# A change to a kernel

A Trainium2 kernel in Tile. Each change is traced through the code before it is run; then its result is given, and at the end why.

## The inputs

From the reference program:

~~~python
D_MODEL = 1024
BATCH = 1
SEQ = 128
DEPTH = 2
DEC_BATCH = 1
DEC_SEQ = 256
PAST_LEN = 128
GRID_W = 64
N_MOD = 9
FFN_DIM = 2816
EPS = 1e-6
GLA_HEADS = 4
GLA_DK = 64
GLA_DV = 128
GLA_GATE_RANK = 16
GLA_TAU = 16.0
GLA_CHUNK = 64
FN_GROUPS = 4
FN_CH = 128
SWA_HEADS = 16
SWA_KV_HEADS = 4
SWA_GROUP = SWA_HEADS // SWA_KV_HEADS
SWA_HD = 64
WINDOW = 128
ATTN_BLOCK = 128
ROPE_BASE = 10000.0
GLA_QK = GLA_HEADS * GLA_DK
GLA_V = GLA_HEADS * GLA_DV
FN_W = FN_GROUPS * FN_CH
L0_SPLITS = (GLA_QK, 2 * GLA_QK, 2 * GLA_QK + GLA_V, 2 * GLA_QK + 2 * GLA_V,
             2 * GLA_QK + 2 * GLA_V + GLA_GATE_RANK, 2 * GLA_QK + 2 * GLA_V + 2 * GLA_GATE_RANK)
L0_IN_DIM = L0_SPLITS[-1] + FN_W
L0_MIX = GLA_V + FN_W
SWA_Q = SWA_HEADS * SWA_HD
SWA_KV = SWA_KV_HEADS * SWA_HD
L1_IN_DIM = SWA_Q + 2 * SWA_KV
kernel_name = "hybrid_diffusion_gla_fnet_swa_step"
_drawn_inputs = setup_inputs
def setup_inputs(seed: int = 0) -> dict:
    key = jax.random.key(seed)
    ks = jax.random.split(key, 32)
    D = D_MODEL
    n = lambda k, shape, s: jax.random.normal(k, shape, jnp.float32) * s
    return {
        "x_prompt": n(ks[0], (BATCH, SEQ, D), 1.0),
        "x_sample": n(ks[1], (DEC_BATCH, DEC_SEQ, D), 1.0),
        "state_l0_gla_fwd": n(ks[2], (DEC_BATCH, GLA_HEADS, GLA_DK, GLA_DV), 0.3),
        "state_l0_gla_bwd": n(ks[3], (DEC_BATCH, GLA_HEADS, GLA_DK, GLA_DV), 0.3),
        "cache_l1_k": n(ks[4], (DEC_BATCH, PAST_LEN, SWA_KV_HEADS, SWA_HD), 1.0),
        "cache_l1_v": n(ks[5], (DEC_BATCH, PAST_LEN, SWA_KV_HEADS, SWA_HD), 1.0),
        "c": n(ks[6], (DEC_BATCH, D), 1.0),
        "c_ctx": n(ks[7], (D,), 1.0),
        "mod_w": n(ks[8], (DEPTH, D, N_MOD * D), 0.5 * D ** -0.5),
        "mod_b": n(ks[9], (DEPTH, N_MOD * D), 0.02),
        "norm_g": 1.0 + n(ks[10], (DEPTH, 3, D), 0.05),
        "ffn_w1": n(ks[11], (DEPTH, 2, D, FFN_DIM), D ** -0.5),
        "ffn_w3": n(ks[12], (DEPTH, 2, D, FFN_DIM), D ** -0.5),
        "ffn_w2": n(ks[13], (DEPTH, 2, FFN_DIM, D), FFN_DIM ** -0.5),
        "l0_w_in": n(ks[14], (D, L0_IN_DIM), D ** -0.5),
        "l0_w_gf": n(ks[15], (GLA_GATE_RANK, GLA_QK), GLA_GATE_RANK ** -0.5),
        "l0_b_gf": n(ks[16], (GLA_QK,), 0.1),
        "l0_w_gb": n(ks[17], (GLA_GATE_RANK, GLA_QK), GLA_GATE_RANK ** -0.5),
        "l0_b_gb": n(ks[18], (GLA_QK,), 0.1),
        "l0_g_head": 1.0 + n(ks[19], (GLA_DV,), 0.05),
        "l0_w_out": n(ks[20], (L0_MIX, D), L0_MIX ** -0.5),
        "l1_w_in": n(ks[21], (D, L1_IN_DIM), D ** -0.5),
        "l1_sink": n(ks[22], (SWA_KV_HEADS, SWA_GROUP), 0.5),
        "l1_w_out": n(ks[23], (SWA_Q, D), SWA_Q ** -0.5),
        "final_g": 1.0 + n(ks[24], (D,), 0.05),
    }
def setup_inputs(seed=0):
    import zlib
    import numpy as np
    out = dict(_drawn_inputs(seed))
    spreads = {}
    factors = {'state_l0_gla_fwd': 8.0,
     'state_l0_gla_bwd': 8.0,
     'cache_l1_k': 3.722,
     'cache_l1_v': 2.997,
     'l0_g_head': 8.0,
     'l1_sink': 47.719}
    for name, (base, spread) in spreads.items():
        noise = np.random.default_rng([zlib.crc32(name.encode()), seed]).standard_normal(out[name].shape)
        drawn = base * np.exp(spread * noise) if base else spread * noise
        out[name] = __import__('jax').numpy.asarray(drawn.astype(out[name].dtype))
    for name, factor in factors.items():
        out[name] = (out[name] * factor).astype(out[name].dtype)
    return out
~~~

## The kernel

This version passes the check below. Parts that the changes do not touch are left out, as marked.

~~~python
from contextlib import ExitStack
import numpy as np
import concourse.bass as bass
import concourse.tile as tile
from concourse import mybir
from concourse._compat import with_exitstack
F32 = mybir.dt.float32
F32R = mybir.dt.float32r
BF16 = mybir.dt.bfloat16
AF = mybir.ActivationFunctionType
ALU = mybir.AluOpType
AX = mybir.AxisListType
PSUM = bass.MemoryType.PSUM
P = 128
D = 1024
KD = D // P
TP, TS = 128, 256
T = TP + TS
FF = 2816
NFT = FF // P
NMOD = 9
EPS = 1e-6
TAU = 16.0
HD = 64
GROUPS = ((0, 0, TP), (1, TP, T))
TM = T + 2
TX = T + 4
TH = T + 16
MORE = {1: 2, 2: 3}
TURN = {3: 2, 5: 3}
LAG = 3
MOD_PACE = ((2, 0), (34, 42), (38, 42), (45, 48), (50, 48), (112, 120), (123, 120), (150, 128))
PSC = 0.125
NP_COLS = dict(modb=(0, 144), ng=(144, 192), fg=(192, 200), cc=(200, 216), bg=(216, 220), gh=(220, 221), sink=(221, 237))
NPAR = 237
@with_exitstack
def trunk(ctx, tc, a):
    nc = tc.nc
    act, dve, pool, pe = nc.scalar, nc.vector, nc.gpsimd, nc.tensor
    const = ctx.enter_context(tc.tile_pool(name="const", bufs=1))
    res = ctx.enter_context(tc.tile_pool(name="res", bufs=1))
    wts = ctx.enter_context(tc.tile_pool(name="wts", bufs=2))
    tmp = ctx.enter_context(tc.tile_pool(name="tmp", bufs=2))
    pso = ctx.enter_context(tc.tile_pool(name="pso", bufs=2, space=PSUM))
    psp = ctx.enter_context(tc.tile_pool(name="psp", bufs=3, space=PSUM))
    def one_bank(name):
        return pso.tile([P, 512], F32, tag="one", name=name)
    def two_banks(name):
        return psp.tile([P, 2, 512], F32, tag="two", name=name)
    def f(ap):
        return ap.bitcast(F32)
# ... lines 52 to 54 left out
    def after(ins, dep, reason="activation table runs"):
        tc.add_manual_dep(
            ins, dep.name,
            mybir.DependencyInfo(mybir.DependencyClass.NoSync, mybir.DependencyReason.DATA),
            reason=reason,
        )
    def actf(out, in_, func, kind, **kw):
        if table["set"] != kind:
            load = act.preload_act_table_set(sets[kind]).ins
            for dep in table["run"]:
                after(load, dep)
            table.update(set=kind, load=load, run=[])
        i = act.activation(out, in_, func, **kw)
        after(i.ins, table["load"])
        table["run"].append(i.ins)
        return i
    par = const.tile([P, NPAR], F32, name="par")
    nc.scalar.dma_start(par, a["params"])
    ident = const.tile([P, P], F32, name="ident")
    nc.scalar.dma_start(ident, a["ident"])
    x = res.tile([P, KD, T], F32, name="x")
    hh = res.tile([P, KD, TH], F32R, name="hh")
    hl = res.tile([P, KD, T], F32R, name="hl")
    def pcol(key):
        lo, hi = NP_COLS[key]
        return par[:, lo:hi]
    ones = const.tile([P, P], F32, name="ones")
    dve.memset(ones, 1.0 / D)
    ones_h = const.tile([P, P], F32, name="ones_h")
    dve.memset(ones_h, 1.0 / (P * 64))
    eps = const.tile([P, 1], F32, name="eps")
    dve.memset(eps, EPS)
    one = const.tile([P, 1], F32, name="one")
    dve.memset(one, 1.0)
    cs = const.tile([P, KD, 32], F32, name="cs")
    dve.memset(cs, 0.0)
    actf(cs[:, :, 0:2], pcol("cc").rearrange("p (c k) -> p k c", c=2), AF.Silu, "silu")
    mods = [[const.tile([P, KD, 2], F32, name=f"mods{l}_{v}") for v in range(NMOD)] for l in range(2)]
    def mod_fix(l, v, d0, d1):
        m = mods[l][v][:, d0:d1]
        if v % 3 == 1:
            g = pcol("ng")[:, (l * 3 + v // 3) * KD + d0 : (l * 3 + v // 3) * KD + d1]
            dve.scalar_tensor_tensor(
                m, m, 1.0, g.unsqueeze(2).broadcast_to([P, d1 - d0, 2]), op0=ALU.add, op1=ALU.mult
            )
        elif v in (2, 8):
            dve.tensor_scalar(m, m, 0.5, None, op0=ALU.mult)
    ready = {(0, 0), (0, 1)}
    def mod_bias(l, v):
        mb = pcol("modb")[:, (l * NMOD + v) * KD : (l * NMOD + v + 1) * KD]
        dve.tensor_tensor(mods[l][v], mods[l][v], mb.unsqueeze(2).broadcast_to([P, KD, 2]), op=ALU.add)
        mod_fix(l, v, 0, KD)
        ready.add((l, v))
    at = {"load": 0, "split": 0, "take": 0}
    cb = const.tile([P, 2, D], F32, name="cb")
    junk = const.tile([P, D], F32, name="junk")
    def mod_dots():
        for n in range(2, 2 * NMOD):
            l, v = divmod(n, NMOD)
            for d in range(KD):
                raw = wts.tile([P, D], F32, tag="modw", name=f"modw{l}_{v}_{d}", bufs=3)
# ... lines 116 to 126 left out
    done = [0]
    def pump():
        want = np.interp(at["take"], *zip(*MOD_PACE))
        while done[0] < want:
            next(dots)
            done[0] += 1
    def need(l, v):
        while (l, v) not in ready:
            next(dots)
            done[0] += 1
        return mods[l][v]
    def rsqrt(mean, n, name):
        lnv = tmp.tile([P, n], F32, tag="rs1", name=f"lnv_{name}", bufs=1)
        actf(lnv, mean, AF.Ln, "exp", bias=eps)
        r0 = tmp.tile([P, n], F32, tag="rs2", name=f"r0_{name}")
        by_act = actf(r0, lnv, AF.Exp, "exp", scale=-0.5).ins
        u = tmp.tile([P, n], F32, tag="rs3", name=f"u_{name}", bufs=1)
        dve.scalar_tensor_tensor(u, mean, EPS, r0, op0=ALU.add, op1=ALU.mult)
        dve.scalar_tensor_tensor(u, u, -0.5, r0, op0=ALU.mult, op1=ALU.mult)
        by_dve = dve.scalar_tensor_tensor(r0, u, 1.5, r0, op0=ALU.add, op1=ALU.mult).ins
        pace["rsqrt"] = (by_act, by_dve)
        return r0
    class Norm:
        def __init__(self, name):
            self.name, self.n = name, 0
            self.ssq = res.tile([P, T], F32, tag="ssq", name=f"ssq_{name}")
        def add(self, d):
            if self.n == 0:
                act.activation(self.ssq, x[:, d], AF.Square)
            else:
                sq = tmp.tile([P, T], F32, tag="sq", name=f"sq_{self.name}_{d}")
                act.activation(sq, x[:, d], AF.Square)
                pool.tensor_tensor(self.ssq, self.ssq, sq, op=ALU.add)
            self.n += 1
        def finish(self):
            mean = one_bank(f"mean_{self.name}")[:, :T]
            pe.matmul(mean, lhsT=ones, rhs=self.ssq, start=True, stop=True)
            self.r = rsqrt(mean, T, self.name)
    def split(hi, lo, src, behind=None):
        i = act.copy(hi, src).ins
        pace["last"] = dve.tensor_tensor(lo, src, f(hi), op=ALU.subtract).ins
        if behind:
            after(i, behind[0], "the norm before later weights")
            after(pace["last"], behind[1], "the norm before later weights")
    class Feed(Norm):
        def __init__(self, l, n):
            super().__init__(f"n{l}{n}")
            self.l, self.i = l, 3 * n
        def shifts(self, d0, d1):
            b = need(self.l, self.i)[:, d0:d1]
            need(self.l, self.i + 1)
            split(hh[:, d0:d1, T:TM], hh[:, d0:d1, TM:TX], b)
        def feed(self, d):
            sc = mods[self.l][self.i + 1][:, d]
            for c, t0, t1 in GROUPS:
                act.mul(hh[:, d, t0:t1], x[:, d, t0:t1], sc[:, c : c + 1])
                dve.scalar_tensor_tensor(
                    hl[:, d, t0:t1], x[:, d, t0:t1], sc[:, c : c + 1], f(hh[:, d, t0:t1]), op0=ALU.mult, op1=ALU.subtract
                )
    class Last(Norm):
        def __init__(self):
            super().__init__("final")
            self.rest, self.means = [], []
        def add(self, d):
            if d < KD - 1:
                super().add(d)
                return
            sq = tmp.tile([P, T], F32, tag="sq", name=f"sq_final_{d}")
            for c, t0, t1 in GROUPS:
                act.activation(sq[:, t0:t1], x[:, d, t0:t1], AF.Square)
            self.rest.append(sq)
        def feed(self, d):
            g = pcol("fg")[:, d : d + 1]
            if d < KD - 1:
                act.mul(x[:, d], x[:, d], g)
            else:
                dve.tensor_scalar(x[:, d], x[:, d], g, None, op0=ALU.mult)
        def finish(self):
            terms = [self.ssq] + self.rest
            for c, t0, t1 in GROUPS:
                mean = one_bank(f"mean_final{c}")[:, : t1 - t0]
                for n, t in enumerate(terms):
                    i = pe.matmul(mean, lhsT=ones, rhs=t[:, t0:t1], start=(n == 0), stop=(n == len(terms) - 1))
                    after(i.ins, pace["product"], "the last products before the means")
                self.means.append(mean)
        def put(self, c, t0, t1, pieces):
            r = rsqrt(self.means[c], t1 - t0, f"final{c}")
            for n, (d0, d1) in enumerate(pieces):
                xs = x[:, d0:d1, t0:t1]
                dve.tensor_tensor(xs, xs, r.unsqueeze(1).broadcast_to([P, d1 - d0, t1 - t0]), op=ALU.mult)
                (nc.sync, nc.scalar)[n % 2].dma_start(a["yT"][:, d0:d1, t0:t1], xs)
    stream = []
    def plan():
        def out(w, nk, key):
            i = 0
            for s in range(4):
                for k0 in range(0, nk, KD):
                    n = min(KD, nk - k0)
                    stream.append(((key, s, k0), w[:, i * 256 : (i + n) * 256], 256))
                    i += n
        def cols(src, key):
            stream.append((key, src, P))
        for l in range(2):
# ... lines 230 to 247 left out
    def load_to(n):
        while at["load"] < min(n, len(stream)):
            i = at["load"]
            src = stream[i][1]
            raws[i] = wts.tile([P, src.shape[-1]], F32, tag="raw", name=f"raw{i}", bufs=3)
            nc.sync.dma_start(raws[i], src)
            at["load"] += 1
    def split_to(n):
        while at["split"] < min(n, len(stream)):
# ... lines 257 to 261 left out
            for h in range(0, w, 1024):
                e = min(1024, w - h)
                hi = wts.tile([P, e], F32R, tag="whi", name=f"whi{i}_{h}", bufs=4)
                lo = wts.tile([P, e], F32R, tag="wlo", name=f"wlo{i}_{h}", bufs=4)
                split(hi, lo, raw[:, h : h + e], pace["rsqrt"] if i == 3 else None)
                parts_of[i].append((hi.rearrange("p (k m) -> p k m", m=m), lo.rearrange("p (k m) -> p k m", m=m)))
            at["split"] += 1
    def take(key, ahead=True):
        i = at["take"]
        assert stream[i][0] == key, (stream[i][0], key)
        if ahead:
            split_to(i + 2)
            load_to(i + 4)
        at["take"] += 1
        return parts_of.pop(i)
    def mm3(out, wh, wl, mh, ml, start, stop):
        first = pe.matmul(out, lhsT=wh, rhs=mh, start=start, stop=False)
        pe.matmul(out, lhsT=wh, rhs=ml, start=False, stop=False)
        pace["product"] = pe.matmul(out, lhsT=wl, rhs=mh, start=False, stop=stop).ins
        return first
    def mm3x(out, wh, wl, k):
        first = pe.matmul(out[:, :TX], lhsT=wh, rhs=hh[:, k, :TX], start=(k == 0), stop=False)
        pe.matmul(out[:, :T], lhsT=wh, rhs=hl[:, k], start=False, stop=False)
        pe.matmul(out[:, :TM], lhsT=wl, rhs=hh[:, k, :TM], start=False, stop=(k == KD - 1))
        return first
    def products(pp, u, by_tile=False):
        for m, k in [(m, k) for k in range(KD) for m in range(2)] if by_tile else [(m, k) for m in range(2) for k in range(KD)]:
            wh, wl = u[m]
            mm3x(pp[:, m], wh[:, k], wl[:, k], k)
    def shifted(pp, name):
        wb = tmp.tile([P, 2, 2], F32, tag="wb", name=f"{name}_wb")
        dve.reduce_sum(wb, pp[:, :, T:TX].rearrange("p a (h c) -> p a c h", h=2), axis=AX.X)
        return wb
    def spread(dst, pp, feed, name):
        wb = shifted(pp, name)
        dve.tensor_tensor(dst, pp[:, :, :T], feed.r.unsqueeze(1).broadcast_to([P, 2, T]), op=ALU.mult)
        for c, t0, t1 in GROUPS:
            dve.tensor_tensor(
                dst[:, :, t0:t1], dst[:, :, t0:t1], wb[:, :, c : c + 1].broadcast_to([P, 2, t1 - t0]), op=ALU.add
            )
    def project(key, feed, dst, name, pp=None):
        u = take(key)
        pp = two_banks(name) if pp is None else pp
        products(pp, u)
        spread(dst, pp, feed, name)
        pump()
    def project_out(nk, parts, l, v, nxt, name, shared=False, order=None):
        gate = need(l, v)
        def finish(acc, s, m):
            d = 2 * s + m
            for c, t0, t1 in GROUPS:
                dve.scalar_tensor_tensor(
                    x[:, d, t0:t1], acc[:, m, t0:t1], gate[:, d, c : c + 1], x[:, d, t0:t1], op0=ALU.mult, op1=ALU.add
                )
            nxt.add(d)
            if not shared:
                nxt.feed(d)
        for s in range(4):
            acc = two_banks(f"{name}_acc{s}")
            for k0 in range(0, nk, KD):
                n = min(KD, nk - k0)
                u = take((name, s, k0))
                ks = sorted(range(n), key=order.index) if order and s < 3 else range(n)
                end = k0 + n == nk
                apart = isinstance(nxt, Last) and s == 3 and end
                for m, k in [(m, k) for m in range(2) for k in ks] if apart else [(m, k) for k in ks for m in range(2)]:
                    mh, ml = parts(k0 + k)
                    wh, wl = u[k // 4]
                    cols = slice(m * P, m * P + P)
                    last = end and k == ks[-1]
                    mm3(acc[:, m, :T], wh[:, k % 4, cols], wl[:, k % 4, cols], mh, ml, k0 == 0 and k == ks[0], last)
                    if apart and last:
                        finish(acc, s, m)
                pump()
            if not apart:
                for m in range(2):
                    finish(acc, s, m)
        if shared:
            for d in range(KD):
                nxt.feed(d)
    def ffn(l, fi, feed, make_next, begun=()):
        name = f"ffn{l}{fi}"
        with tc.tile_pool(name=f"g_{name}", bufs=1) as gp:
            gh = gp.tile([P, NFT, T], F32R, name=f"gh_{name}")
            gl = gp.tile([P, NFT, T], F32R, name=f"gl_{name}")
            def combine(ft, pp):
                e = tmp.tile([P, 2, T], F32, tag="ev", name=f"{name}_e{ft}")
                dve.tensor_tensor(e, pp[:, :, :T], feed.r.unsqueeze(1).broadcast_to([P, 2, T]), op=ALU.mult)
                wb = shifted(pp, f"{name}{ft}")
                for c, t0, t1 in GROUPS:
                    actf(e[:, 0, t0:t1], e[:, 0, t0:t1], AF.Silu, "silu", bias=wb[:, 0, c : c + 1])
                    dve.scalar_tensor_tensor(
                        e[:, 1, t0:t1], e[:, 1, t0:t1], wb[:, 1, c : c + 1], e[:, 0, t0:t1], op0=ALU.add, op1=ALU.mult
                    )
                split(gh[:, ft], gl[:, ft], e[:, 1])
            waiting = []
            for ft in range(NFT):
                if ft < len(begun):
                    pp = begun[ft]
                else:
                    u = take(("w13", l, fi, ft))
                    pp = two_banks(f"{name}_p{ft}")
                    products(pp, u, ft == 0)
                waiting.append((ft, pp))
                if ft == 0:
                    continue
# ... lines 368 to 377 left out
    def next_feed(l, n):
        def make():
            feed = Feed(l, n)
            feed.shifts(0, KD)
            return feed
        return make
    def mixer_gla_fnet(l, feed, make_next):
        with tc.tile_pool(name="mix0", bufs=1) as mp, tc.tile_pool(name="mix0w", bufs=2) as mw:
            cst = {}
            for key, shape in (("cs_p", [P, 2, P]), ("cs_s", [P, 2, 2, P]), ("cc", [P, 256]), ("mask", [P, 256]),
                               ("rmask", [P, T]), ("wg", [32, 2, 256]), ("s0f", [P, 2, P]), ("s0b", [P, 2, P])):
                cst[key] = mp.tile(shape, F32, name=f"c_{key}")
                nc.scalar.dma_start(cst[key], a[key])
            gh8 = mp.tile([P, 1], F32, name="gh8")
            dve.tensor_scalar(gh8, pcol("gh"), PSC, None, op0=ALU.mult)
            qk = mp.tile([P, 2, 2, T], F32, tag="qk", name="qk")
# ... lines 394 to 401 left out
            lr = mp.tile([32, T], F32, name="lr")
            dve.tensor_tensor(lr, pl[:32, :T], feed.r[:32], op=ALU.mult)
            for c, t0, t1 in GROUPS:
                dve.tensor_scalar(
                    lr[:, t0:t1], lr[:, t0:t1], pl[:32, T + c : T + c + 1], pl[:32, TM + c : TM + c + 1], op0=ALU.add, op1=ALU.add
                )
            spread(qk[:, 0], pp, feed, "in0_0")
            pump()
            project(("in0", 1), feed, qk[:, 1], "in0_1")
            qd, ki, dec = {}, {}, {}
            kt = mp.tile([P, 3, 2, 2, P], F32, name="kt")
            ke = {}
            for dr in range(2):
                for pr in range(2):
                    nm = f"{dr}{pr}"
                    z = one_bank(f"z{nm}")[:, :T]
                    pe.matmul(z, lhsT=cst["wg"][:, dr, pr * P : pr * P + P], rhs=lr, start=True, stop=True)
                    bias = pcol("bg")[:, 2 * dr + pr : 2 * dr + pr + 1]
                    az = tmp.tile([P, T], F32, tag="sq", name=f"az{nm}")
                    act.activation(az, z, AF.Abs, bias=bias)
                    mz = tmp.tile([P, T], F32, tag="rs2", name=f"mz{nm}")
                    dve.tensor_scalar(mz, z, bias, 0.0, op0=ALU.add, op1=ALU.min)
                    actf(az, az, AF.Exp, "exp", scale=-1.0)
                    actf(az, az, AF.Ln, "exp", bias=one)
                    dve.tensor_tensor(mz, mz, az, op=ALU.subtract)
                    b = tmp.tile([P, T], F32, tag="sq", name=f"b{nm}")
                    rv = slice(None, None, -1) if dr else slice(None)
                    dve.tensor_tensor_scan(b[:, rv], cst["rmask"], mz[:, rv], 0.0, op0=ALU.mult, op1=ALU.add)
                    b6 = b.rearrange("p (c t) -> p c t", c=6)
                    bl = b6[:, :, 0:1] if dr else b6[:, :, 63:64]
                    df = mw.tile([P, T], F32, tag="ke", name=f"df{nm}")
                    pool.tensor_tensor(df.rearrange("p (c t) -> p c t", c=6), bl.broadcast_to([P, 6, 64]), b6, op=ALU.subtract)
                    qd[dr, pr] = mp.tile([P, T], F32, name=f"qd{nm}")
                    actf(qd[dr, pr], b, AF.Exp, "exp", scale=1.0 / TAU)
                    e6 = qd[dr, pr].rearrange("p (c t) -> p c t", c=6)
                    dec[dr, pr] = mp.tile([P, 6], F32, name=f"dec{nm}")
                    dve.tensor_copy(dec[dr, pr], e6[:, :, 0] if dr else e6[:, :, 63])
                    dve.tensor_tensor(qd[dr, pr], qk[:, 0, pr], qd[dr, pr], op=ALU.mult)
                    ki[dr, pr] = mp.tile([P, T], F32, name=f"ki{nm}")
                    actf(ki[dr, pr], b, AF.Exp, "exp", scale=-1.0 / TAU)
                    dve.tensor_tensor(ki[dr, pr], qk[:, 1, pr], ki[dr, pr], op=ALU.mult)
                    actf(df, df, AF.Exp, "exp", scale=1.0 / TAU)
                    pool.tensor_tensor(df, qk[:, 1, pr], df, op=ALU.mult)
                    ke[dr, pr] = df
            def turn_keys(dr):
                for pr in range(2):
                    pt = one_bank(f"ket{dr}{pr}")[:, :T]
                    for t in range(3):
                        pe.transpose(pt[:, t * P : t * P + P], ke[dr, pr][:, t * P : t * P + P], ident)
                    act.copy(kt[:, :, dr, pr], pt.rearrange("p (t k) -> p t k", t=3))
            v = mp.tile([P, 3, 512], F32, name="v0")
            def turn_values(i, vt):
                pf = two_banks(f"vt{i}").rearrange("p a b -> p (a b)")
                for t in range(3):
                    for m in range(2):
                        o = (2 * t + m) * P
                        pe.transpose(pf[:, o : o + P], vt[:, m, t * P : t * P + P], ident)
                act.copy(v[:, :, i * 256 : i * 256 + 256], pf[:, :768].rearrange("p (t m) -> p t m", t=3))
            sg = mp.tile([P, 4, T], F32, name="sg")
            for i in range(2):
                project(("og", i), feed, sg[:, 2 * i : 2 * i + 2], f"og{i}")
                actf(sg[:, 2 * i : 2 * i + 2], sg[:, 2 * i : 2 * i + 2], AF.Silu, "silu")
            uu, vts = [], []
            for i in range(2):
                vts.append(tmp.tile([P, 2, T], F32, tag="ev", name=f"vT{i}"))
                project(("v0", i), feed, vts[i], f"v0_{i}")
                turn_keys(i)
            def channels(i):
                uu.append(tmp.tile([P, 2, T], F32, tag="ev", name=f"u{i}"))
                project(("u0", i), feed, uu[i], f"u0_{i}")
            st = mp.tile([P, 6, 2, P], F32, tag="qk", name="states")
            s_in = {(0, 2): cst["s0f"], (1, 5): cst["s0b"]}
            def advance(c, dr, to):
                t, hf = c // 2, c % 2
                pd = one_bank(f"delta{c}{dr}")
                rows = slice(64 * hf, 64 * hf + 64)
                for pr in range(2):
                    for par_ in range(2):
                        hd = 2 * pr + par_
                        pe.matmul(
                            pd[64 * par_ : 64 * par_ + 64, pr * P : pr * P + P],
                            lhsT=kt[rows, t, dr, pr, 64 * par_ : 64 * par_ + 64],
                            rhs=v[rows, t, hd * P : hd * P + P], start=True, stop=True,
                        )
                if to is None or c in (0, 1):
                    s = mp.tile([P, 2, P], F32, name=f"s{c}{dr}")
                else:
                    s = st[:, 3 * dr + (c - 2) % 3]
                prev = s_in.get((dr, c))
                for pr in range(2):
                    cols = slice(pr * P, pr * P + P)
                    if prev is None:
                        dve.tensor_copy(s[:, pr], pd[:, cols])
                    else:
                        dve.scalar_tensor_tensor(
                            s[:, pr], prev[:, pr], dec[dr, pr][:, c : c + 1], pd[:, cols], op0=ALU.mult, op1=ALU.add
                        )
                if to is not None:
                    s_in[dr, to] = s
                return s
            fh = mp.tile([P, 2, T], F32R, name="fh")
            fl = mp.tile([P, 2, T], F32R, name="fl")
            def outputs(k):
                return (fh[:, k - 4], fl[:, k - 4]) if k in (4, 5) else (hh[:, k, :T], hl[:, k, :T])
            def fourier(g):
                pa = two_banks(f"fa{g}").rearrange("p a b -> p (a b)")
                for t in range(3):
                    pe.matmul(pa[:, t * 256 : t * 256 + 256], lhsT=uu[g // 2][:, g % 2, t * P : t * P + P], rhs=cst["cc"], start=True, stop=True)
                y = mw.tile([P, 3, 256], F32, tag="fy", name=f"fy{g}", bufs=1)
                act.copy(y[:, :2].rearrange("p t c -> p (t c)"), pa[:, :512])
                dve.tensor_tensor(y[:, 2], y[:, 1], pa[:, 512:768], op=ALU.subtract)
                dve.tensor_tensor(y[:, 1], y[:, 1], pa[:, 512:768], op=ALU.add)
                pb = one_bank(f"fb{g}")[:, :T]
                for part, (o, tab) in enumerate(((0, cst["cs_p"]), (P, cst["cs_s"][:, 0]), (2 * P, cst["cs_s"][:, 1]))):
                    for i in range(2):
                        pe.matmul(pb[:, o : o + P], lhsT=y[:, part, i * P : i * P + P], rhs=tab[:, i], start=(i == 0), stop=(i == 1))
                oh, ol = outputs(4 + g)
                act.copy(oh[:, :P], pb[:, :P])
                act.copy(oh[:, P:].rearrange("p (t e) -> p e t", e=2), pb[:, P:].rearrange("p (e t) -> p e t", e=2))
                dve.tensor_tensor(ol[:, :P], pb[:, :P], f(oh[:, :P]), op=ALU.subtract)
                dve.tensor_tensor(
                    ol[:, P:].rearrange("p (t e) -> p e t", e=2), pb[:, P:].rearrange("p (e t) -> p e t", e=2),
                    f(oh[:, P:]).rearrange("p (t e) -> p e t", e=2), op=ALU.subtract,
                )
            def scores(t):
                ts = slice(t * P, t * P + P)
                pa = two_banks(f"at{t}")
                for pr in range(2):
                    for dr in range(2):
                        i = 2 * pr + dr
                        for par_ in range(2):
                            rows = slice(64 * par_, 64 * par_ + 64)
                            pe.matmul(pa[:, par_, i * P : i * P + P], lhsT=ki[dr, pr][rows, ts], rhs=qd[dr, pr][rows, ts], start=True, stop=True)
                pa = pa.rearrange("p a (r d x) -> p (a r) d x", r=2, d=2)
                mk = [cst["mask"][:, d * P : d * P + P].unsqueeze(1).broadcast_to([P, 4, P]) for d in range(2)]
                w = tmp.tile([P, 4, P], F32, tag="rs1", name=f"am{t}", bufs=1)
                dve.tensor_tensor(w, pa[:, :, 0], mk[0], op=ALU.mult)
                w2 = mw.tile([P, 4, P], F32, tag="as", name=f"as{t}")
                dve.tensor_tensor(w2, pa[:, :, 1], mk[1], op=ALU.mult)
                pool.tensor_tensor(w2, w2, w, op=ALU.add)
                return w2
            def attend(t, am):
                ts = slice(t * P, t * P + P)
                po = two_banks(f"o{t}")
                sq = tmp.tile([P, 2, 256], F32, tag="rs3", name=f"osq{t}", bufs=1)
                todo = [(dr, c) for c in (2 * t, 2 * t + 1) for dr in range(2) if (dr, c) in s_in]
                for pr in range(2):
                    for par_ in range(2):
                        hd = 2 * pr + par_
                        pe.matmul(po[:, par_, pr * P : pr * P + P], lhsT=v[:, t, hd * P : hd * P + P], rhs=am[:, 2 * par_ + pr],
                                  start=True, stop=not todo, skip_group_check=True)
                    for n_, (dr, c) in enumerate(todo):
                        o0 = pr * P + (c % 2) * 64
                        for par_ in range(2):
                            rows = slice(64 * par_, 64 * par_ + 64)
                            pe.matmul(po[:, par_, o0 : o0 + 64], lhsT=s_in[dr, c][rows, pr], rhs=qd[dr, pr][rows, c * 64 : c * 64 + 64],
                                      start=False, stop=(n_ == len(todo) - 1), skip_group_check=True)
                act.activation(sq, po[:, :, :256], AF.Square)
                pm = one_bank(f"om{t}")
                pe.matmul(pm, lhsT=ones_h, rhs=sq.rearrange("p a t -> p (a t)"), start=True, stop=True)
                r = rsqrt(pm, 512, f"o{t}")
                r2 = r.rearrange("p (a t) -> p a t", a=2)
                dve.tensor_tensor(r2, po[:, :, :256], r2, op=ALU.mult)
                r4 = r.rearrange("p (h t) -> p h t", h=4)
                dve.scalar_tensor_tensor(r4, r4, gh8, sg[:, :, ts], op0=ALU.mult, op1=ALU.mult)
                split(hh[:, :4, ts], hl[:, :4, ts], r4)
            def deltas():
                for i in range(3):
                    advance(2 + i, 0, 3 + i)
                    advance(5 - i, 1, 4 - i)
                    if i == 0:
                        advance(0, 0, 1)
                        advance(1, 1, 0)
                    if i == 1:
                        nc.sync.dma_start(a["sf"], advance(1, 0, None))
                        nc.sync.dma_start(a["sb"], advance(0, 1, None))
            turn_values(0, vts[0])
            channels(0)
            turn_values(1, vts[1])
            deltas()
            am = [scores(0), scores(1)]
            fourier(0)
            fourier(1)
            channels(1)
            attend(0, am[0])
            am.append(scores(2))
            attend(1, am[1])
            fourier(2)
            attend(2, am[2])
            fourier(3)
            nxt = make_next()
            project_out(KD, outputs, l, 5, nxt, "out0", True, [4, 5, 6, 7, 0, 1, 2, 3])
        return nxt
    def mixer_swa(l, feed, make_next):
        with tc.tile_pool(name="mix1", bufs=1) as mp, tc.tile_pool(name="mix1w", bufs=2) as mw:
            cst = {}
            for key, shape, dt in (("rot", [P, P], F32), ("rope", [P, 2, TS], F32), ("band", [P, 2, P], BF16), ("identb", [P, P], BF16)):
                cst[key] = mp.tile(shape, dt, name=f"c_{key}")
                nc.scalar.dma_start(cst[key], a[key])
            kc = mp.tile([P, 2, T], F32, name="kc")
            vc = mp.tile([P, 256], F32, name="vc")
# ... lines 603 to 606 left out
            nsink = mp.tile([P, 16], F32, name="nsink")
            dve.tensor_scalar(nsink, pcol("sink"), -1.0, None, op0=ALU.mult)
            def rope(src, dst, nm):
                pr = one_bank(f"rot{nm}").rearrange("p (m t) -> p m t", m=2)
                for m in range(2):
                    pe.matmul(pr[:, m], lhsT=cst["rot"], rhs=src[:, m], start=True, stop=True)
                t2 = mw.tile([P, 2, TS], F32, tag="rp2", name=f"rp2{nm}")
                dve.tensor_tensor(t2, pr, cst["rope"][:, 1:2].broadcast_to([P, 2, TS]), op=ALU.mult)
                pool.tensor_tensor(dst, src, cst["rope"][:, 0:1].broadcast_to([P, 2, TS]), op=ALU.mult)
                pool.tensor_tensor(dst, dst, t2, op=ALU.add)
# ... lines 617 to 623 left out
            kr = mp.tile([P, 2, T], F32, name="kr")
# ... lines 625 to 627 left out
            vt = mp.tile([P, 3, 256], F32, name="v1")
            vT = tmp.tile([P, 2, T], F32, tag="ev", name="vT1")
            spread(vT, pq, feed, "in1_v")
            pump()
            qs = mp.tile([P, 8, T], F32, name="qs")
            def queries(i, pp=None):
                project(("in1", i), feed, qs[:, 2 * i : 2 * i + 2], f"in1_q{i}", pp)
            def turn(i):
                q2 = qs[:, 2 * i : 2 * i + 2, P:]
                rope(q2, q2, f"q{i}")
# ... lines 638 to 651 left out
            def score_banks():
                turns[0] += 1
                return banks[turns[0] % 2]
# ... lines 655 to 671 left out
            def probs(kp, blk, g, s):
                nm = f"{kp}{blk}{g}"
                if blk == 0:
                    n, j0, bufs = 4, 4 * kp, 1
                    tile_ = mw.tile([P, 2, 4, P], F32, tag="pw0", name=f"pw{nm}", bufs=1)
                    s, w = s.rearrange("p a (g k) -> p g a k", g=4), tile_.rearrange("p a g k -> p g a k")
                else:
                    n, j0, bufs = 1, 4 * kp + g, LAG + 2
                    tile_ = mw.tile([P, 2, T], F32, tag="pw", name=f"pw{nm}", bufs=LAG + 2)
                    s, w = s[:, :, :T].unsqueeze(1), tile_.unsqueeze(1)
                sink = nsink[:, 2 * j0 : 2 * (j0 + n)]
                mx = mw.tile([P, 2 * n], F32, tag=f"mx{n}", name=f"mx{nm}", bufs=bufs)
                dve.reduce_max(mx.rearrange("p (g a) -> p g a", g=n), s, axis=AX.X)
                dve.scalar_tensor_tensor(mx, mx, -PSC, sink, op0=ALU.mult, op1=ALU.min)
                es = mw.tile([P, 2 * n], F32, tag=f"es{n}", name=f"es{nm}", bufs=bufs)
                last = dve.tensor_tensor(es, mx, sink, op=ALU.subtract).ins
                sm = mw.tile([P, 2 * n], F32, tag=f"sm{n}", name=f"sm{nm}", bufs=bufs)
# ... lines 689 to 695 left out
                return tile_
            def scale(behind=None):
                w, sm, es, n = unscaled.pop(0)
                i = dve.tensor_tensor(sm, sm, es, op=ALU.add)
                if behind:
                    after(i.ins, behind, "the next block's maxima before the sums")
                dve.reciprocal(sm, sm)
                for i in range(2 * n):
                    g, par_ = divmod(i, 2)
                    e = pool if par_ else dve
                    e.tensor_scalar(w[:, g, par_], w[:, g, par_], sm[:, i : i + 1], None, op0=ALU.mult)
            def turn_probs(kp, blk, g, w):
                nm = f"{kp}{blk}{g}"
                pt = banks[2]
                w = w.rearrange("p a g k -> p a (g k)") if blk == 0 else w
                n = 512 if blk == 0 else T
                for par_ in range(2):
                    for i in range(n // P):
                        pe.transpose(pt[:, par_, i * P : i * P + P], w[:, par_, i * P : i * P + P], ident)
                wt = mw.tile([P, 2, n], F32, tag="pT0" if blk == 0 else "pT", name=f"pT{nm}", bufs=1 if blk == 0 else 2)
                act.copy(wt, pt[:, :, :n])
                return wt
            outs = {}
            def attend(kp, blk, g, wt):
                ts = slice(blk * P, blk * P + P)
                if (kp, blk) not in outs:
                    outs[kp, blk] = one_bank(f"av{kp}{blk}")
                po = outs[kp, blk]
                if blk == 0:
                    for par_, rows in enumerate(halves):
                        c0 = (2 * kp + par_) * 64
                        pe.matmul(po[rows], lhsT=vt[:, 0, c0 : c0 + 64], rhs=wt[:, par_], start=True, stop=True, skip_group_check=True)
                else:
                    for i, vv in enumerate((vc, vt[:, 1], vt[:, 2])):
                        for par_, rows in enumerate(halves):
                            c0 = (2 * kp + par_) * 64
                            pe.matmul(po[rows, g * P : g * P + P], lhsT=vv[:, c0 : c0 + 64], rhs=wt[:, par_, i * P : i * P + P],
                                      start=(i == 0), stop=(i == 2), skip_group_check=True)
                if g == 3:
                    split(hh[:, kp * 4 : kp * 4 + 4, ts], hl[:, kp * 4 : kp * 4 + 4, ts], po.rearrange("p (g t) -> p g t", g=4))
# ... lines 736 to 759 left out
    feed, begun = Feed(0, 0), []
    with tc.tile_pool(name="boot", bufs=1) as bp, tc.manual_schedule(engines={mybir.EngineType.PE}):
        raw_mod, rows = {}, {}
        def load(q):
            nc.sync.dma_start(x[:, 2 * q : 2 * q + 2], a["xT"][:, 2 * q : 2 * q + 2])
            for half in range(2):
                raw_mod[q, half] = bp.tile([P, 4, 512], F32, name=f"raw_mod0_{q}{half}")
                nc.sync.dma_start(raw_mod[q, half], a["modw0"][q, half].rearrange("p (k c) -> p k c", k=4))
# ... lines 768 to 773 left out
        def begin(ft, *ks):
            if ft == len(begun):
                units.append(take(("w13", 0, 0, ft), False))
                begun.append(two_banks(f"ffn00_p{ft}"))
            for k in ks:
                for i in range(2):
                    wh, wl = units[ft][i]
                    mm3x(begun[ft][:, i], wh[:, k], wl[:, k], k)
        def sums(q):
            acc = one_bank(f"mod0_{q}")[:, :P]
            for half in range(2):
                for k in range(4):
                    for j in range(4):
                        pe.matmul(
                            acc[32 * j : 32 * j + 32, :], lhsT=cs[:, 4 * half + k, :], rhs=raw_mod[q, half][:, k, j * P : j * P + P],
                            start=(half == 0 and k == 0), stop=(half == 1 and k == 3), tile_position=(0, 32 * j),
                        )
            rows[q] = bp.tile([P, P], F32, name=f"modrow0_{q}")
            dve.tensor_copy(rows[q], acc)
# ... lines 793 to 831 left out
    feed = ffn(0, 0, feed, next_feed(0, 1), begun)
    feed = mixer_gla_fnet(0, feed, next_feed(0, 2))
    feed = ffn(0, 1, feed, next_feed(1, 0))
    feed = ffn(1, 0, feed, next_feed(1, 1))
    feed = mixer_swa(1, feed, next_feed(1, 2))
# ... lines 837 to 840 left out
_OUTS = {
    "yT": (P, KD, T), "sf": (P, 2, P), "sb": (P, 2, P), "k_out": (2, P, P), "v_out": (P, 256),
}
def _tiles(w):
    k, n = w.shape
    return w.reshape(k // P, P, n).transpose(1, 0, 2)
def _col(v):
    return v.reshape(-1, P).T
def _out_w(w):
    k = w.shape[0] // P
    return w.reshape(k, P, 4, 256).transpose(1, 2, 0, 3).reshape(P, 4 * k * 256)
def _constants():
# ... lines 853 to 856 left out
    same = (s[:, None] // 64) == (s[None, :] // 64)
# ... lines 858 to 861 left out
    def dft(n):
        k = (np.arange(n)[:, None] * np.arange(n)[None, :]) % n
        ang = 2.0 * np.pi * k / n
        return np.cos(ang), np.sin(ang)
# ... lines 866 to 878 left out
    row = np.repeat(np.arange(TS // 64), 64).astype(np.float32)
# ... lines 880 to 882 left out
    cos, sin = np.tile(np.cos(ang).T, (2, 1)), np.tile(np.sin(ang).T, (2, 1))
# ... lines 884 to 889 left out
def _layout(i):
# ... lines 891 to 897 left out
    mw = i["mod_w"].reshape(2, KD, P, NMOD, D).transpose(0, 3, 1, 2, 4).reshape(2 * NMOD, KD, P, D)
# ... lines 899 to 903 left out
    o["w2"] = np.stack([np.stack([_out_w(i["ffn_w2"][l, n]) for n in range(2)]) for l in range(2)])
    def cols(w, lo, n):
        return w[:, lo : lo + n].reshape(KD, P, n // P, P).transpose(1, 2, 0, 3).reshape(P, KD * n)
    w = i["l0_w_in"]
# ... lines 908 to 929 left out
def kernel(**inputs):
# ... lines 931 to 936 left out
    aps = {
        k: nc.dram_tensor(f"in_{k}", v.shape, mybir.dt.from_np(v.dtype), kind="ExternalInput").ap()
        for k, v in arrays.items()
    }
    for k, shape in _OUTS.items():
        aps[k] = nc.dram_tensor(f"out_{k}", shape, F32, kind="ExternalOutput").ap()
# ... lines 943 to 946 left out
    st = [r[k].transpose(1, 0, 2).reshape(1, 4, 64, P) for k in ("out_sf", "out_sb")]
# ... lines 948 to 955 left out
~~~

## The check

Each version is built for the chip and then run in the instruction-level simulator with its race detector on. The run must end, and the outputs must be finite and agree with the reference within bounds. A version can fail by a data race, a semaphore race, a deadlock, NaN or inf, wrong values, a read of memory that it has not written, or a refusal by the build. The simulator fills memory that was never written with NaN and refuses most reads of bytes that still belong to an earlier tile. Tile gives a tile its slot at its first write; tiles of one tag take their slots in the order in which the code first writes them, while other ready work may be reordered; a deadlock over slots is found when the kernel is built.

## Change 1, to the kernel above

~~~diff
--- before.py
+++ after.py
@@ -288,6 +288,10 @@
         for m, k in [(m, k) for k in range(KD) for m in range(2)] if by_tile else [(m, k) for m in range(2) for k in range(KD)]:
             wh, wl = u[m]
             mm3x(pp[:, m], wh[:, k], wl[:, k], k)
+    def half(pp, u, m):
+        wh, wl = u[m]
+        for k in range(KD):
+            mm3x(pp[:, m], wh[:, k], wl[:, k], k)
     def shifted(pp, name):
         wb = tmp.tile([P, 2, 2], F32, tag="wb", name=f"{name}_wb")
         dve.reduce_sum(wb, pp[:, :, T:TX].rearrange("p a (h c) -> p a c h", h=2), axis=AX.X)
@@ -412,6 +416,7 @@
             kt = mp.tile([P, 3, 2, 2, P], F32, name="kt")
             ke = {}
             for dr in range(2):
+                kes = mw.tile([P, 2, T], F32, tag="fy", name=f"df{dr}")
                 for pr in range(2):
                     nm = f"{dr}{pr}"
                     z = one_bank(f"z{nm}")[:, :T]
@@ -429,7 +434,7 @@
                     dve.tensor_tensor_scan(b[:, rv], cst["rmask"], mz[:, rv], 0.0, op0=ALU.mult, op1=ALU.add)
                     b6 = b.rearrange("p (c t) -> p c t", c=6)
                     bl = b6[:, :, 0:1] if dr else b6[:, :, 63:64]
-                    df = mw.tile([P, T], F32, tag="ke", name=f"df{nm}")
+                    df = kes[:, pr]
                     pool.tensor_tensor(df.rearrange("p (c t) -> p c t", c=6), bl.broadcast_to([P, 6, 64]), b6, op=ALU.subtract)
                     qd[dr, pr] = mp.tile([P, T], F32, name=f"qd{nm}")
                     actf(qd[dr, pr], b, AF.Exp, "exp", scale=1.0 / TAU)
@@ -466,51 +471,69 @@
                 vts.append(tmp.tile([P, 2, T], F32, tag="ev", name=f"vT{i}"))
                 project(("v0", i), feed, vts[i], f"v0_{i}")
                 turn_keys(i)
-            def channels(i):
+            def channels(i, between):
                 uu.append(tmp.tile([P, 2, T], F32, tag="ev", name=f"u{i}"))
-                project(("u0", i), feed, uu[i], f"u0_{i}")
+                u = take(("u0", i))
+                pp = two_banks(f"u0_{i}")
+                half(pp, u, 0)
+                between()
+                half(pp, u, 1)
+                spread(uu[i], pp, feed, f"u0_{i}")
+                pump()
             st = mp.tile([P, 6, 2, P], F32, tag="qk", name="states")
             s_in = {(0, 2): cst["s0f"], (1, 5): cst["s0b"]}
-            def advance(c, dr, to):
-                t, hf = c // 2, c % 2
-                pd = one_bank(f"delta{c}{dr}")
-                rows = slice(64 * hf, 64 * hf + 64)
-                for pr in range(2):
-                    for par_ in range(2):
-                        hd = 2 * pr + par_
-                        pe.matmul(
-                            pd[64 * par_ : 64 * par_ + 64, pr * P : pr * P + P],
-                            lhsT=kt[rows, t, dr, pr, 64 * par_ : 64 * par_ + 64],
-                            rhs=v[rows, t, hd * P : hd * P + P], start=True, stop=True,
-                        )
-                if to is None or c in (0, 1):
-                    s = mp.tile([P, 2, P], F32, name=f"s{c}{dr}")
-                else:
-                    s = st[:, 3 * dr + (c - 2) % 3]
-                prev = s_in.get((dr, c))
-                for pr in range(2):
-                    cols = slice(pr * P, pr * P + P)
-                    if prev is None:
-                        dve.tensor_copy(s[:, pr], pd[:, cols])
+            steps = ((2, 0, 3), (5, 1, 4), (0, 0, 1), (1, 1, 0), (4, 0, 5), (3, 1, 2), (1, 0, None), (0, 1, None), (3, 0, 4), (4, 1, 3))
+            chain = ((2, 0), (5, 1), (0, 0), (1, 1), (3, 0), (4, 1), (1, 0), (0, 1), (4, 0), (3, 1))
+            def deltas():
+                banks = [two_banks("delta0"), two_banks("delta1"), one_bank("delta2").unsqueeze(1)]
+                pds, to_of = {}, {}
+                for n, (c, dr, to) in enumerate(steps):
+                    pds[c, dr], to_of[c, dr] = banks[n // 4][:, n % 4 // 2, n % 2 * 256 : n % 2 * 256 + 256], to
+                for n in range(0, len(steps), 2):
+                    for pr in range(2):
+                        for par_ in range(2):
+                            for c, dr, to in steps[n : n + 2]:
+                                t, hf = c // 2, c % 2
+                                rows = slice(64 * hf, 64 * hf + 64)
+                                hd = 2 * pr + par_
+                                pe.matmul(
+                                    pds[c, dr][64 * par_ : 64 * par_ + 64, pr * P : pr * P + P],
+                                    lhsT=kt[rows, t, dr, pr, 64 * par_ : 64 * par_ + 64],
+                                    rhs=v[rows, t, hd * P : hd * P + P], start=True, stop=True, skip_group_check=True,
+                                )
+                for c, dr in chain:
+                    to = to_of[c, dr]
+                    if to is None or c in (0, 1):
+                        s = mp.tile([P, 2, P], F32, name=f"s{c}{dr}")
                     else:
-                        dve.scalar_tensor_tensor(
-                            s[:, pr], prev[:, pr], dec[dr, pr][:, c : c + 1], pd[:, cols], op0=ALU.mult, op1=ALU.add
-                        )
-                if to is not None:
-                    s_in[dr, to] = s
-                return s
+                        s = st[:, 3 * dr + (c - 2) % 3]
+                    prev = s_in.get((dr, c))
+                    for pr in range(2):
+                        cols = slice(pr * P, pr * P + P)
+                        if prev is None:
+                            dve.tensor_copy(s[:, pr], pds[c, dr][:, cols])
+                        else:
+                            dve.scalar_tensor_tensor(
+                                s[:, pr], prev[:, pr], dec[dr, pr][:, c : c + 1], pds[c, dr][:, cols], op0=ALU.mult, op1=ALU.add
+                            )
+                    if to is not None:
+                        s_in[dr, to] = s
+                    else:
+                        nc.sync.dma_start(a["sb" if dr else "sf"], s)
             fh = mp.tile([P, 2, T], F32R, name="fh")
             fl = mp.tile([P, 2, T], F32R, name="fl")
             def outputs(k):
                 return (fh[:, k - 4], fl[:, k - 4]) if k in (4, 5) else (hh[:, k, :T], hl[:, k, :T])
-            def fourier(g):
+            def by_channel(g):
                 pa = two_banks(f"fa{g}").rearrange("p a b -> p (a b)")
                 for t in range(3):
                     pe.matmul(pa[:, t * 256 : t * 256 + 256], lhsT=uu[g // 2][:, g % 2, t * P : t * P + P], rhs=cst["cc"], start=True, stop=True)
-                y = mw.tile([P, 3, 256], F32, tag="fy", name=f"fy{g}", bufs=1)
+                y = mw.tile([P, 2, T], F32, tag="fy", name=f"fy{g}").rearrange("p a b -> p (a b)").rearrange("p (t c) -> p t c", t=3)
                 act.copy(y[:, :2].rearrange("p t c -> p (t c)"), pa[:, :512])
                 dve.tensor_tensor(y[:, 2], y[:, 1], pa[:, 512:768], op=ALU.subtract)
                 dve.tensor_tensor(y[:, 1], y[:, 1], pa[:, 512:768], op=ALU.add)
+                return y
+            def by_token(g, y):
                 pb = one_bank(f"fb{g}")[:, :T]
                 for part, (o, tab) in enumerate(((0, cst["cs_p"]), (P, cst["cs_s"][:, 0]), (2 * P, cst["cs_s"][:, 1]))):
                     for i in range(2):
@@ -536,27 +559,33 @@
                 mk = [cst["mask"][:, d * P : d * P + P].unsqueeze(1).broadcast_to([P, 4, P]) for d in range(2)]
                 w = tmp.tile([P, 4, P], F32, tag="rs1", name=f"am{t}", bufs=1)
                 dve.tensor_tensor(w, pa[:, :, 0], mk[0], op=ALU.mult)
-                w2 = mw.tile([P, 4, P], F32, tag="as", name=f"as{t}")
+                if t < 2:
+                    w2 = mw.tile([P, 4, P], F32, tag="as", name=f"as{t}")
+                else:
+                    w2 = tmp.tile([P, 4, P], F32, tag="rs2", name=f"as{t}")
                 dve.tensor_tensor(w2, pa[:, :, 1], mk[1], op=ALU.mult)
                 pool.tensor_tensor(w2, w2, w, op=ALU.add)
                 return w2
-            def attend(t, am):
-                ts = slice(t * P, t * P + P)
-                po = two_banks(f"o{t}")
-                sq = tmp.tile([P, 2, 256], F32, tag="rs3", name=f"osq{t}", bufs=1)
-                todo = [(dr, c) for c in (2 * t, 2 * t + 1) for dr in range(2) if (dr, c) in s_in]
+            def attend(t, am, po):
                 for pr in range(2):
                     for par_ in range(2):
                         hd = 2 * pr + par_
                         pe.matmul(po[:, par_, pr * P : pr * P + P], lhsT=v[:, t, hd * P : hd * P + P], rhs=am[:, 2 * par_ + pr],
-                                  start=True, stop=not todo, skip_group_check=True)
+                                  start=True, stop=False, skip_group_check=True)
+                todo = [(dr, c) for c in (2 * t, 2 * t + 1) for dr in range(2) if (dr, c) in s_in]
+                for pr in range(2):
                     for n_, (dr, c) in enumerate(todo):
                         o0 = pr * P + (c % 2) * 64
                         for par_ in range(2):
                             rows = slice(64 * par_, 64 * par_ + 64)
                             pe.matmul(po[:, par_, o0 : o0 + 64], lhsT=s_in[dr, c][rows, pr], rhs=qd[dr, pr][rows, c * 64 : c * 64 + 64],
                                       start=False, stop=(n_ == len(todo) - 1), skip_group_check=True)
+            def squares(t, po):
+                sq = tmp.tile([P, 2, 256], F32, tag="rs3", name=f"osq{t}", bufs=1)
                 act.activation(sq, po[:, :, :256], AF.Square)
+                return sq
+            def gated(t, po, sq):
+                ts = slice(t * P, t * P + P)
                 pm = one_bank(f"om{t}")
                 pe.matmul(pm, lhsT=ones_h, rhs=sq.rearrange("p a t -> p (a t)"), start=True, stop=True)
                 r = rsqrt(pm, 512, f"o{t}")
@@ -565,30 +594,31 @@
                 r4 = r.rearrange("p (h t) -> p h t", h=4)
                 dve.scalar_tensor_tensor(r4, r4, gh8, sg[:, :, ts], op0=ALU.mult, op1=ALU.mult)
                 split(hh[:, :4, ts], hl[:, :4, ts], r4)
-            def deltas():
-                for i in range(3):
-                    advance(2 + i, 0, 3 + i)
-                    advance(5 - i, 1, 4 - i)
-                    if i == 0:
-                        advance(0, 0, 1)
-                        advance(1, 1, 0)
-                    if i == 1:
-                        nc.sync.dma_start(a["sf"], advance(1, 0, None))
-                        nc.sync.dma_start(a["sb"], advance(0, 1, None))
-            turn_values(0, vts[0])
-            channels(0)
-            turn_values(1, vts[1])
-            deltas()
-            am = [scores(0), scores(1)]
-            fourier(0)
-            fourier(1)
-            channels(1)
-            attend(0, am[0])
-            am.append(scores(2))
-            attend(1, am[1])
-            fourier(2)
-            attend(2, am[2])
-            fourier(3)
+            y, am, po = {}, {}, {}
+            with tc.manual_schedule(engines={mybir.EngineType.PE}):
+                turn_values(0, vts[0])
+                channels(0, lambda: turn_values(1, vts[1]))
+                am[0] = scores(0)
+                channels(1, deltas)
+                am[1] = scores(1)
+                am[2] = scores(2)
+                for g in range(2):
+                    y[g] = by_channel(g)
+                pair = two_banks("o01")
+                po[0], po[1] = pair[:, :, :256], pair[:, :, 256:]
+                for t in range(2):
+                    attend(t, am[t], po[t])
+                po[2] = two_banks("o2")[:, :, :256]
+                attend(2, am[2], po[2])
+                for g in range(2):
+                    by_token(g, y[g])
+                gated(0, po[0], squares(0, po[0]))
+                gated(1, po[1], squares(1, po[1]))
+                for g in range(2, 4):
+                    y[g] = by_channel(g)
+                gated(2, po[2], squares(2, po[2]))
+                for g in range(2, 4):
+                    by_token(g, y[g])
             nxt = make_next()
             project_out(KD, outputs, l, 5, nxt, "out0", True, [4, 5, 6, 7, 0, 1, 2, 3])
         return nxt
~~~

### Trace

**Step 1, the diff in order.**
- `half`: new helper, one bank `pp[:, m]`, k = 0..7.
- `kes`: tile `[P, 2, T]`, tag "fy", replaces tag "ke"; `df = kes[:, pr]`.
- `channels(i, between)`: open-coded projection, with a callback between banks 0 and 1.
- `deltas`: ten updates packed in `delta0`, `delta1` (two banks each) and `delta2` (one bank); the DVE chain follows `chain`.
- `fourier` becomes `by_channel` and `by_token`; `y` uses tag "fy" with 2 slots.
- `scores(2)`: `w2` moves to tmp tag "rs2".
- `attend`: takes `po`, issues all four start matmuls first, then the state terms; `squares` and `gated` are split off.
- Tail: PE order is fixed by `manual_schedule`; `o01` holds po[0] in columns 0:256 and po[1] in 256:512 of both banks.

**Step 2, `half`.** m=0 and m=1 lie in different banks. `start=(k == 0)` comes once per bank in `mm3x`, and `deltas` or `turn_values` in between write other tiles. No bit of `pp` is touched in between.

**Step 3, tag "fy".** Slots are 2·384·4 = 3072 B, two of them: 6144 B. Before: "fy" 3072 plus "ke" 2·1536, also 6144 B. First writes in order: df0, df1, y0, y1, y2, y3. y0 needs df0 free: `turn_keys(0)` reads it earlier. y1 needs df1 free: `turn_keys(1)` is earlier. y2 and y3 need y0 and y1 free: `by_token(0)` and `by_token(1)` stand before `by_channel(2)`. The view of y has 768 elements as (3, 256), right. No cycle.

**Step 4, the chain in `deltas`.** (2,0): prev s0f, writes st[0], s_in(0,3). (5,1): prev s0b, writes st[3], s_in(1,4). (0,0) and (1,1): no prev, copied, giving s_in(0,1) and s_in(1,0). (3,0): prev st[0], writes st[1]. (4,1): prev st[3], writes st[5]. (1,0): prev s00, sent to sf. (0,1): prev s11, sent to sb. (4,0): prev st[1], writes st[2], s_in(0,5). (3,1): prev st[5], writes st[4], s_in(1,2). Each prev exists before use. `pds`: n=0..3 in delta0, 4..7 in delta1, 8 and 9 in delta2 with middle index 0. Ranges are disjoint; every matmul has start and stop, so cleared bits cost nothing here.

**Step 5, row tiles in one bank.** n=0 is (2,0) with hf=0, rows 0:64; n=1 is (5,1) with hf=1, rows 64:128. The innermost loop `for c, dr, to in steps[n : n + 2]` issues them back to back into delta0 bank 0, the same output partitions, columns 0:128 and 256:384. The last pair, (3,0) and (4,1), does the same in delta2. The Trainium skill's PSUM page says that two TensorE writes from different row tiles of one tiling mode into one bank × quadrant raise a collision, and no semaphore comes between two PE instructions here. The old code gave each `advance` its own `one_bank`. This is a real hazard on the chip. Whether the race detector models it is not shown by the printed lines; the bytes are disjoint and the queue is one. It stays open as possible.

**Step 6, slots of tag "two" (3).** vt0, u0_0, vt1, at0, u0_1, delta0, delta1, at1, at2, fa0, fa1, o01, o2, fa2, fa3. At the fullest point u0_1, delta0 and delta1 are live; their predecessors u0_0, vt1 and at0 are read by DVE or ACT without needing later PE work. at1 needs one freed: the chain frees delta0 without later PE work, as `pds` is all written. Later o01 and o2 are held while `gated(0)` needs only `one_bank`; fa2 uses the third slot, and o01 is read out without later PE work. Tag "one": delta2, fb0, fb1, om0, om1, om2 and so on, each drained by ACT or DVE. No deadlock appears.

**Step 7, SBUF tags.** "rs2" has 2 slots: `feed.r` is last read in `spread` of u0_1, and the mz tiles are done. as2 takes one slot, r0_o0 the other, and r0_o1 needs as2 free, whose last reader `attend(2)` precedes it on PE. "rs3", one slot: osq0, u_o0, osq1, u_o1 in code order; osq0 is read by the om0 matmul before u_o0. "ev": u0 follows vT0, whose transposes are earlier; u1 follows vT1. "as" now has as0 and as1 only. as2 has 512·4 = 2048 B, the same as r0_o.

**Step 8, do the written bits in `attend` survive?** New loop, for t=0:
`for pr in range(2): for par_ in range(2): pe.matmul(po[:, par_, pr * P : pr * P + P], ... start=True, stop=False, ...)`.
PE order: pr0/bank0 start, pr0/bank1 start, pr1/bank0 start, pr1/bank1 start. Each output spans 128 partitions, so all four quadrants. The PSUM page says that a start matmul clears the bits of the whole 2 KiB bank on the quadrants it writes, then sets its own columns. After pr1/bank0, columns 0:128 of bank 0 have clear bits and 128:256 set bits; bank 1 likewise.

Then the state terms with `start=False`. t=0: `todo` = [(1,0), (0,1)]. pr=0, (1,0): o0 = 0, columns 0:64, bits clear, so it overwrites the intra-chunk product. (0,1): o0 = 64, columns 64:128, overwritten too. pr=1: columns 128:256, bits set, added correctly. Heads 0 (bank 0) and 1 (bank 1) lose `v·am` for every prompt token.

The old loop placed the `todo` terms of pr=0 before the start of pr=1, so its bits were still set. Under `manual_schedule` PE follows the new code order.

**Step 9, t=1 and t=2.** t=1: `todo` = (0,2), (1,2), (0,3), (1,3). For pr=0 the first term at o0=0 overwrites, the second adds; again only `v·am` is lost. t=2 is the same in its own tile. Does attend(1) in `o01` damage po[0]? Its starts clear bits of columns 0:256, but all of po[0]'s terms were already issued and data stays. That sharing closes.

**Step 10, does anything hide the loss?** `squares`, `gated` and `split` pass po into hh[:, 0] and hh[:, 1], then into `project_out`, so yT for all tokens. The lost part is a whole attention term of two of four heads, and `l0_g_head` is scaled by 8. The values stay finite, since the bytes were written. `skip_group_check=True` on these matmuls suggests that the group check does not object.

**Step 11, weighing.** The overwrite in step 8 is certain on every schedule and gives finite wrong outputs. The row-tile conflict in step 5 would come earlier in the run, but only if the simulator checks it. No space, slot or legality fault was found. The expected failure is wrong values in yT, with a bank conflict as the second candidate.

Verdict before the run: it gives wrong values (chance of passing: 5 in 100).

### Result

The version failed with a data race.

~~~text
PsumBankConflict: PSUM bank conflict (core 0): PE WRITE(delta0_3539) and the earlier PE WRITE(delta0_3539) both use PSUM bank 2, partitions 0-31, and nothing orders them: the earlier instruction is PE instruction #2139 and engine PE is only synchronized with PE instructions through #2106. PSUM collision: two Tensor Engine matmuls from different row tiles (stationary operands at SBUF partitions 0 and 64, tiling mode 64x64) write the same PSUM bank quadrant (partitions 0-63 and 0-63) without ordering. The PE array runs different row tiles of one tiling mode concurrently; on trn2 this is NRT error 1004 (PSUM_COLLISION) at 4 or more fp32 columns per matmul and silently wrong sums at 1-2 columns.
Prior Instruction I-3542 :  PE Matmult wait:S[DVE_49]>=429 out=[dt.float32@delta0_3539_set:[[1024, 64], [1, 128]]] in=[dt.float32@v0_3104_set+512:[[1536, 64], [1, 128]], dt.float32@kt_3013_set+512:[[1536, 64], [1, 64]]] start_tensor_calc=True stop_tensor_calc=True tile_size=(64, 64) tile_position=(0, 0) 
Current Instruction I-3543 :  PE Matmult out=[dt.float32@delta0_3539_set+256:[[1024, 64], [1, 128]]] in=[dt.float32@v0_3104_set+99328:[[1536, 64], [1, 128]], dt.float32@kt_3013_set+99584:[[1536, 64], [1, 64]]] start_tensor_calc=True stop_tensor_calc=True tile_size=(64, 64) tile_position=(64, 0) 
~~~

## Trying a fix

Step 5 found it: I-3542 and I-3543 are (2,0) and (5,1), stationary partitions 0 and 64, both in bank 2 of delta0_3539. Banks can be chosen by `c % 2`; four plus two suffice. Step 8's separate lost product is mended too, by one start per bank.

~~~diff
--- before.py
+++ after.py
@@ -486,8 +486,9 @@
             chain = ((2, 0), (5, 1), (0, 0), (1, 1), (3, 0), (4, 1), (1, 0), (0, 1), (4, 0), (3, 1))
             def deltas():
-                banks = [two_banks("delta0"), two_banks("delta1"), one_bank("delta2").unsqueeze(1)]
+                banks = [two_banks("delta0"), two_banks("delta1"), one_bank("delta2").unsqueeze(1), one_bank("delta3").unsqueeze(1)]
                 pds, to_of = {}, {}
                 for n, (c, dr, to) in enumerate(steps):
-                    pds[c, dr], to_of[c, dr] = banks[n // 4][:, n % 4 // 2, n % 2 * 256 : n % 2 * 256 + 256], to
+                    j = n // 2
+                    pds[c, dr], to_of[c, dr] = banks[j // 4 * 2 + c % 2][:, j % 4 // 2, j % 2 * 256 : j % 2 * 256 + 256], to
                 for n in range(0, len(steps), 2):
                     for pr in range(2):
@@ -572,5 +573,5 @@
                         hd = 2 * pr + par_
                         pe.matmul(po[:, par_, pr * P : pr * P + P], lhsT=v[:, t, hd * P : hd * P + P], rhs=am[:, 2 * par_ + pr],
-                                  start=True, stop=False, skip_group_check=True)
+                                  start=(pr == 0), stop=False, skip_group_check=True)
                 todo = [(dr, c) for c in (2 * t, 2 * t + 1) for dr in range(2) if (dr, c) in s_in]
                 for pr in range(2):
~~~

Every pair in `steps` has one even and one odd c, so each parity fills four halves of a two-bank tile and one single bank; no bank sees two row tiles. All eight PSUM banks are then held beside u0_1, but the chain drains them without later PE work. In `attend`, pr=1 overwrites clear bits and both halves keep theirs. The remaining risk is a check that rejects an unstarted first write, or a further hidden fault. Chance of passing: 84 in 100.

The patched version passed the check.

The pass confirms that the grouping by `c % 2` ends the reported conflict, though the patched version was not run on a chip. It cures both faults by the code, but no run tested the `start` hunk alone. "one start per bank" holds only within one `attend` call: both banks of `o01` get a second start at t=1. It gives up a spare slot: `delta2` and `delta3` hold both of tag "one". The six delta banks and the two of `u0_1` together make the eight, and each parity uses only columns 0:256 of its single bank. Bank 2 in the message counts PSUM banks; it is the first of the two banks of `delta0`.

## Why change 1 failed

The deciding rule stands in the Trainium skill's PSUM page and in the message: different row tiles of one tiling mode must not write one bank × quadrant unordered, even at disjoint columns, and in-order issue does not separate them. Before the change, each `advance` had its own `one_bank` and a single `rows`.

A chip would be harmed as well: the outputs are 128 columns wide, and the page measures error 1004 from 4 columns up.

In the patched `attend` the pr=1 product comes without start and finds its own columns clear, because the start of pr=0 cleared the whole bank, so the bits of pr=0 stay set.

The trace in hindsight. Step 5 found the exact pair and called it "a real hazard on the chip", but left open whether the race detector models it, adding that "the bytes are disjoint and the queue is one". By the PSUM page it cited, neither ground removes the hazard, and the result shows that the check reports such a PSUM bank conflict as a data race. The `steps` order and the bank index put the pair on every schedule, before `attend`. Step 11 therefore ranked it wrongly behind step 8.

Step 8's second fault holds by the page's written-bits rule, though the failing run stopped before it, so no run showed its wrong values.

Step 10 misplaces the damage. The bank is `par_` and the columns follow `pr`, so `r4` orders heads as 2·par_ + pr. Heads 0 and 1 reach `hh[:, 0]` and `hh[:, 2]`, not `hh[:, 1]`.

To carry over. When small matmuls are packed into shared PSUM banks, list for each bank and quadrant the tile size and the start partition of every stationary operand. Two different row tiles of one tiling mode that write there with nothing ordering them can collide, even at disjoint columns and on one queue.
